# Reordering the forget-gate product and the first two projections at the start of the tensor engine's program

A Trainium2 kernel in raw Bass, reviewed for correctness before it was run.

## The reference

~~~python
import jax, jax.numpy as jnp
from jax import lax
import numpy as np
D_MODEL = 2048
BATCH = 1
SEQ = 512
DEPTH = 1
CHUNK = 64
Q_BLOCK = 128
N_MIXERS = 3
N_HEADS = 4
HEAD_DIM = 256
ATTN_WIDTH = N_HEADS * HEAD_DIM
DIFF_QK_DIM = HEAD_DIM // 2
D_FF = -(-8 * D_MODEL // (3 * 256)) * 256
RMS_EPS = 1e-6
DIFF_EPS = 1e-5
ALIBI_MAX_EXP = 8.0
HI = lax.Precision.HIGHEST
kernel_name = "chunk_causal_hybrid_fox_stickbreak_diffattn"
def _rmsnorm(x, g, eps=RMS_EPS):
    xf = x.astype(jnp.float32)
    y = xf * lax.rsqrt(jnp.mean(xf * xf, axis=-1, keepdims=True) + eps)
    return (y * g.astype(jnp.float32)).astype(x.dtype)
def _heads(a):
    b, s, _ = a.shape
    return a.reshape(b, s, N_HEADS, -1).transpose(0, 2, 1, 3)
def _merge_heads(o):
    b, h, s, dv = o.shape
    return o.transpose(0, 2, 1, 3).reshape(b, s, h * dv)
def _positions(t0, L):
    t = t0 + jnp.arange(Q_BLOCK, dtype=jnp.int32)
    kpos = jnp.arange(L, dtype=jnp.int32)
    return t, kpos
def _forgetting_attention(h, w_in, b_f, w_out):
    b, s, _ = h.shape
    A = ATTN_WIDTH
    proj = h @ w_in
    q = _heads(proj[..., :A]) * (HEAD_DIM ** -0.5)
    k = _heads(proj[..., A:2 * A])
    v = _heads(proj[..., 2 * A:3 * A])
    f_logit = proj[..., 3 * A:].astype(jnp.float32) + b_f.astype(jnp.float32)
    cum = jnp.cumsum(jax.nn.log_sigmoid(f_logit), axis=1).transpose(0, 2, 1)
    outs = []
    for t0 in range(0, s, Q_BLOCK):
        L = t0 + Q_BLOCK
        t, kpos = _positions(t0, L)
        logits = (jnp.einsum('bhqd,bhkd->bhqk', q[:, :, t0:L], k[:, :, :L]).astype(jnp.float32)
                  + cum[:, :, t0:L, None] - cum[:, :, None, :L])
        mask = kpos[None, :] <= t[:, None]
        p = jax.nn.softmax(jnp.where(mask, logits, -jnp.inf), axis=-1)
        outs.append(jnp.einsum('bhqk,bhkd->bhqd', p.astype(v.dtype), v[:, :, :L]))
    return _merge_heads(jnp.concatenate(outs, axis=2)) @ w_out
def _stick_breaking_attention(h, w_in, w_out):
    b, s, _ = h.shape
    A = ATTN_WIDTH
    proj = h @ w_in
    q = _heads(proj[..., :A]) * (HEAD_DIM ** -0.5)
    k = _heads(proj[..., A:2 * A])
    v = _heads(proj[..., 2 * A:])
    upper = jnp.tril(jnp.ones((Q_BLOCK, Q_BLOCK), jnp.float32), -1)
    outs = []
    for t0 in range(0, s, Q_BLOCK):
        L = t0 + Q_BLOCK
        n = L // Q_BLOCK
        t, kpos = _positions(t0, L)
        z = jnp.einsum('bhqd,bhkd->bhqk', q[:, :, t0:L], k[:, :, :L]).astype(jnp.float32)
        mask = kpos[None, :] < t[:, None]
        lom = jnp.where(mask, jax.nn.log_sigmoid(-z), 0.0)
        lom5 = lom.reshape(b, N_HEADS, Q_BLOCK, n, Q_BLOCK)
        inner = jnp.einsum('bhqnk,kj->bhqnj', lom5, upper, precision=HI)
        later = jnp.tril(jnp.ones((n, n), jnp.float32), -1)
        cross = jnp.einsum('bhqm,mn->bhqn', lom5.sum(-1), later, precision=HI)
        tail = (inner + cross[..., None]).reshape(b, N_HEADS, Q_BLOCK, L)
        a = jnp.where(mask, jnp.exp(jax.nn.log_sigmoid(z) + tail), 0.0)
        outs.append(jnp.einsum('bhqk,bhkd->bhqd', a.astype(v.dtype), v[:, :, :L]))
    return _merge_heads(jnp.concatenate(outs, axis=2)) @ w_out
def _differential_attention(h, w_in, lq1, lk1, lq2, lk2, subln, w_out, lambda_init):
    b, s, _ = h.shape
    A = ATTN_WIDTH
    f32 = jnp.float32
    proj = h @ w_in
    q = proj[..., :A].reshape(b, s, N_HEADS, 2, DIFF_QK_DIM).transpose(3, 0, 2, 1, 4) * (DIFF_QK_DIM ** -0.5)
    k = proj[..., A:2 * A].reshape(b, s, N_HEADS, 2, DIFF_QK_DIM).transpose(3, 0, 2, 1, 4)
    v = _heads(proj[..., 2 * A:])
    lam = (jnp.exp(jnp.sum(lq1.astype(f32) * lk1.astype(f32)))
           - jnp.exp(jnp.sum(lq2.astype(f32) * lk2.astype(f32))) + lambda_init)
    slopes = jnp.exp2(-ALIBI_MAX_EXP * jnp.arange(1, N_HEADS + 1, dtype=f32) / N_HEADS)
    outs = []
    for t0 in range(0, s, Q_BLOCK):
        L = t0 + Q_BLOCK
        t, kpos = _positions(t0, L)
        dist = jnp.abs(t[:, None] - kpos[None, :]).astype(f32)
        bias = -slopes[:, None, None] * dist[None]
        mask = (kpos // CHUNK)[None, :] <= (t // CHUNK)[:, None]
        def probs(qq, kk):
            logits = jnp.einsum('bhqd,bhkd->bhqk', qq[:, :, t0:L], kk[:, :, :L]).astype(f32) + bias
            return jax.nn.softmax(jnp.where(mask, logits, -jnp.inf), axis=-1)
        a = probs(q[0], k[0]) - lam * probs(q[1], k[1])
        outs.append(jnp.einsum('bhqk,bhkd->bhqd', a.astype(v.dtype), v[:, :, :L]))
    o = _rmsnorm(jnp.concatenate(outs, axis=2), subln, DIFF_EPS) * (1.0 - lambda_init)
    return _merge_heads(o) @ w_out
def _swiglu(h, w_gate_up, w_down):
    gu = h @ w_gate_up
    g, u = gu[..., :D_FF], gu[..., D_FF:]
    return (jax.nn.silu(g) * u) @ w_down
def setup_inputs(seed: int = 0) -> dict:
    key = jax.random.key(seed)
    keys = jax.random.split(key, 20)
    D, H, A = D_MODEL, N_HEADS, ATTN_WIDTH
    n_fox = len(range(0, DEPTH, N_MIXERS))
    n_sb = len(range(1, DEPTH, N_MIXERS))
    n_diff = len(range(2, DEPTH, N_MIXERS))
    def nrm(i, shape, scale):
        return jax.random.normal(keys[i], shape, jnp.float32) * scale
    return {
        "x": nrm(0, (BATCH, SEQ, D), 1.0),
        "norm_mix": 1.0 + nrm(1, (DEPTH, D), 0.02),
        "fox_w_in": nrm(2, (n_fox, D, 3 * A + H), D ** -0.5),
        "fox_b_f": 2.0 + nrm(3, (n_fox, H), 0.5),
        "fox_w_out": nrm(4, (n_fox, A, D), A ** -0.5),
        "sb_w_in": nrm(5, (n_sb, D, 3 * A), D ** -0.5),
        "sb_w_out": nrm(6, (n_sb, A, D), A ** -0.5),
        "diff_w_in": nrm(7, (n_diff, D, 3 * A), D ** -0.5),
        "diff_lambda_q1": nrm(8, (n_diff, DIFF_QK_DIM), 0.1),
        "diff_lambda_k1": nrm(9, (n_diff, DIFF_QK_DIM), 0.1),
        "diff_lambda_q2": nrm(10, (n_diff, DIFF_QK_DIM), 0.1),
        "diff_lambda_k2": nrm(11, (n_diff, DIFF_QK_DIM), 0.1),
        "diff_subln": 1.0 + nrm(12, (n_diff, HEAD_DIM), 0.02),
        "diff_w_out": nrm(13, (n_diff, A, D), A ** -0.5),
        "norm_ffn": 1.0 + nrm(14, (DEPTH, D), 0.02),
        "ffn_w_gate_up": nrm(15, (DEPTH, D, 2 * D_FF), D ** -0.5),
        "ffn_w_down": nrm(16, (DEPTH, D_FF, D), D_FF ** -0.5),
        "final_norm": 1.0 + nrm(17, (D,), 0.02),
    }
def reference(x, norm_mix, fox_w_in, fox_b_f, fox_w_out, sb_w_in, sb_w_out,
              diff_w_in, diff_lambda_q1, diff_lambda_k1, diff_lambda_q2, diff_lambda_k2,
              diff_subln, diff_w_out, norm_ffn, ffn_w_gate_up, ffn_w_down, final_norm):
    for i in range(DEPTH):
        kind, j = i % N_MIXERS, i // N_MIXERS
        h = _rmsnorm(x, norm_mix[i])
        if kind == 0:
            y = _forgetting_attention(h, fox_w_in[j], fox_b_f[j], fox_w_out[j])
        elif kind == 1:
            y = _stick_breaking_attention(h, sb_w_in[j], sb_w_out[j])
        else:
            lambda_init = 0.8 - 0.6 * float(np.exp(-0.3 * i))
            y = _differential_attention(h, diff_w_in[j], diff_lambda_q1[j], diff_lambda_k1[j],
                                        diff_lambda_q2[j], diff_lambda_k2[j], diff_subln[j],
                                        diff_w_out[j], lambda_init)
        x = x + y
        h = _rmsnorm(x, norm_ffn[i])
        x = x + _swiglu(h, ffn_w_gate_up[i], ffn_w_down[i])
    return _rmsnorm(x, final_norm)
_drawn_inputs = setup_inputs
def setup_inputs(seed=0):
    import zlib
    import numpy as np
    out = dict(_drawn_inputs(seed))
    spreads = {}
    factors = {'norm_mix': 4.331, 'norm_ffn': 4.0, 'final_norm': 2.822}
    for name, (base, spread) in spreads.items():
        noise = np.random.default_rng([zlib.crc32(name.encode()), seed]).standard_normal(out[name].shape)
        drawn = base * np.exp(spread * noise) if base else spread * noise
        out[name] = __import__('jax').numpy.asarray(drawn.astype(out[name].dtype))
    for name, factor in factors.items():
        out[name] = (out[name] * factor).astype(out[name].dtype)
    return out
~~~

## The kernel before

This version passed the check below.

Parts that the change does not touch are left out, as marked.

~~~python
from contextlib import ExitStack
import concourse.bass as bass
from concourse import mybir
F32 = mybir.dt.float32
F32R = mybir.dt.float32r
ALU = mybir.AluOpType
ACT = mybir.ActivationFunctionType
AX = mybir.AxisListType.X
P = 128
SLAB = 2048
RAW = 3
RING = 2
BANK = 512
RMS_EPS = 1e-6
FLT_MAX = 3.4028234e38
QK, VV = 4, 2
PER_HEAD = QK + VV
PASSES = ((0, 0), (0, 1), (1, 0))
class At:
    def __init__(self, off, per=0, i=0):
        assert per % (RAW * RING) == 0
        self.off, self.per, self.i = off, per, i
# ... lines 23 to 29 left out
def fox_layer(nc, x, norm_mix, w_in, b_f, w_out, norm_ffn, w_gu, w_down, norm_out, out):
    _, S, D = x.shape
    H = b_f.shape[1]
    A = w_out.shape[1]
    HD = A // H
    F = w_down.shape[1]
    NT, ND = S // P, D // P
    NH = HD // P
    NK = A // P
    NC = D // BANK
    OWN = (3, 2, 3)
    G = 4
    GROUPS = F // P // G
    FFN = 3 * G
    SCALE = HD ** -0.5
    FIRST_WO = PER_HEAD * H
    FIRST_FFN = FIRST_WO + 2 * NC
    SLABS = FIRST_FFN + FFN * GROUPS
    TRI = NT * (NT + 1) // 2 * P
# ... lines 49 to 53 left out
    PT_BANKS = len(pt_cols)
# ... lines 55 to 60 left out
    with ExitStack() as ctx:
        def sb(name, shape, dt=F32):
            return ctx.enter_context(nc.sbuf_tensor(name, shape, dt))
        def sem(name):
            return ctx.enter_context(nc.semaphore(name))
# ... lines 66 to 72 left out
        with nc.sbuf_tensor("xres", [P, NT, D], F32) as xres, nc.sbuf_tensor("gain", [P, D], F32) as gain:
# ... lines 74 to 95 left out
        ps = ctx.enter_context(nc.psum_tensor("ps", [P, 8, BANK], F32))
        PROJ = (0, 1)
        PVB = (2, 3)
        SC = (4, 5, 6, 7)
        YB = ((0, 1, 7, 4), (2, 3, 5, 6))
        GU = ((2, 3), (0, 1))
        TP = (SC, YB[0])
# ... lines 103 to 109 left out
        lo_ready = sem("lo_ready")
        slab_used = sem("slab_used")
        const_set = sem("const_set")
        sq_done = sem("sq_done")
# ... lines 114 to 122 left out
        pad_hi = sem("pad_hi")
        pad_lo = sem("pad_lo")
        f_done = sem("f_done")
        gate_v = sem("gate_v")
        gate_s = sem("gate_s")
# ... lines 128 to 171 left out
        def wait_used(eng, at):
            n = at.off
            if n < FIRST_WO:
                eng.wait_ge(slab_used, at.per * at.i + (n + 1))
            elif n < FIRST_FFN:
                cb, second = divmod(n - FIRST_WO, 2)
                if second:
                    eng.wait_ge(y_done, NT * (cb + 1))
                else:
                    eng.wait_ge(slab_used, FIRST_WO + cb + 1)
            else:
                j = n - FIRST_FFN
                if j < 2 * G:
                    eng.wait_ge(slab_used, (2 * G) * at.i + (FIRST_WO + NC + j + 1))
                else:
                    eng.wait_ge(y_done, (NT * NC) * at.i + (NT * NC + NT * (j - 2 * G + 1)))
# ... lines 188 to 190 left out
        def _(sp):
            def load(at, view, source, first=False):
                if not first:
                    sp.wait_ge(lo_ready, at.count(1 - RAW))
                sp.dma_start(view, source).then_inc(raw_in[at.raw], 16)
            def tile_of(at, cols):
                return raw[:, at.raw, :].rearrange("p (k n) -> p k n", n=cols)
            def load_head(h):
                at = At(0, PER_HEAD, h)
                for j in range(PER_HEAD):
                    a = at.plus(j)
                    col = h * HD + ((j // NH) * A + (j % NH) * P)
                    load(a, tile_of(a, P), w_in_v[:, :, bass.ds(col, P)],
                         first=isinstance(h, int) and j < RAW)
            for tb in range(NT):
                sp.dma_start(xres[:, tb, :], x_v[:, tb, :]).then_inc(x_in[tb], 16)
                if tb == 0:
                    sp.dma_start(gain[:], norm_mix.rearrange("a d -> (a d)").partition_broadcast(P)
                                 ).then_inc(gain_in, 16)
            with nc.allow_non_contiguous_dma(reason="the gate's four columns"):
                sp.dma_start(wf[:], w_in_v[:, :, 3 * A:3 * A + H]).then_inc(wf_in, 16)
            sp.dma_start(bf_all[:], b_f.rearrange("a h -> (a h)").partition_broadcast(P)).then_inc(bf_in, 16)
# ... lines 213 to 275 left out
        CONSTS = 9
        @block.scalar
        def _(act):
            def split_hi(at, first=False):
                act.wait_ge(raw_in[at.raw], at.landed())
                if not first:
                    wait_used(act, at.plus(-RING))
                nc.scalar.activation(split[0][:, at.ring, :], raw[:, at.raw, :], ACT.Copy).then_inc(hi_ready, 1)
# ... lines 284 to 317 left out
            def take_qk(h, at, j):
                wait_used(act, at.plus(j))
                nc.scalar.activation(qk[j // NH][0][:, j % NH, :], ps[:, PROJ[j % 2], :], ACT.Copy,
                                     scale=SCALE if j < NH else 1.0).then_inc(qk_hi, 1)
            def head(at, h, before=None):
# ... lines 323 to 340 left out
                for j in range(VV):
                    wait_used(act, at.plus(QK + j))
                    nc.scalar.activation(vT[:, j, :], ps[:, PROJ[j % 2], :], ACT.Copy).then_inc(v_taken, 1)
                    if j == 0:
                        split_hi(at.plus(6))
# ... lines 346 to 356 left out
            for r in range(4):
                nc.scalar.activation(pad(0)[:, :, r::32], wf[:], ACT.Copy).then_inc(pad_hi, 1)
            split_hi(At(0), first=True)
            take_hT(0, NT - 1)
            split_hi(At(1), first=True)
            act.wait_ge(gate_v, 1)
            nc.scalar.activation(tmp[:, 1, :], tmp[:, 0, :], ACT.Abs).then_inc(gate_s, 1)
# ... lines 364 to 433 left out
        def _(dve):
# ... lines 435 to 487 left out
            def take_qk(h, j):
                dve.wait_ge(qk_hi, QK * h + (j + 1))
                hi, lo = (part[:, j % NH, :] for part in qk[j // NH])
                nc.vector.scalar_tensor_tensor(lo, ps[:, PROJ[j % 2], :], SCALE if j < NH else 1.0, f32(hi),
                                               ALU.mult, ALU.subtract).then_inc(qk_done, 1)
            def head(at, h, head_col, before=None):
# ... lines 494 to 505 left out
                if not fresh:
                    take_pT(before)
                take_qk(h, 2)
                split_lo(at.plus(4))
                if not fresh:
                    take_o(before)
                take_qk(h, 3)
                split_lo(at.plus(5))
                split_lo(at.plus(6))
            for tb in range(NT):
                normalise(0, tb)
                if tb:
                    take_hT(0, tb - 1)
            for r in range(4):
                dve.wait_ge(pad_hi, r + 1)
                nc.vector.tensor_tensor(pad(1)[:, :, r::32], wf[:], f32(pad(0)[:, :, r::32]),
                                        ALU.subtract).then_inc(pad_lo, 1)
            split_lo(At(0))
            take_hT(0, NT - 1)
            split_lo(At(1))
            nc.vector.reduce_sum(head_of[:], rows[:], AX).then_inc(stat, 1)
            nc.vector.reduce_sum(row_of[:, 0:4], rows[:].rearrange("p h r -> p r h"), AX).then_inc(stat, 1)
            dve.wait_ge(stat, 2)
            nc.vector.tensor_scalar(row_of[:, 6:8], row_of[:, 2:4], -1.0, None, ALU.mult).then_inc(stat, 1)
            nc.vector.tensor_tensor(row_of[:, 4:5], row_of[:, 0:1], row_of[:, 1:2], ALU.add).then_inc(stat, 1)
            nc.vector.tensor_tensor(row_of[:, 5:6], row_of[:, 2:3], row_of[:, 3:4], ALU.add).then_inc(stat, 1)
            z, soft, logs, cum, mixed = tmp[:, 0, :], tmp[:, 3, :], tmp[:, 1, :], tmp[:, 2, :], tmp[:, 3, :]
            dve.wait_ge(bf_in, 16)
            nc.vector.tensor_tensor(bf_all[:], bf_all[:], head_of[:], ALU.mult).then_inc(stat, 1)
            dve.wait_ge(stat, 6)
            nc.vector.reduce_sum(bf[:], bf_all[:], AX).then_inc(stat, 1)
            dve.wait_ge(stat, 7)
            dve.wait_ge(f_done, 1)
            nc.vector.tensor_scalar(z, ps[:, SC[0], :], bf[:, 0:1], None, ALU.add).then_inc(gate_v, 1)
            dve.wait_ge(gate_s, 3)
            nc.vector.scalar_tensor_tensor(logs, z, 0.0, soft, ALU.min, ALU.subtract).then_inc(gate_v, 1)
            dve.wait_ge(gate_v, 2)
            nc.vector.memset(z, 1.0).then_inc(gate_v, 1)
            dve.wait_ge(gate_v, 3)
            nc.vector.tensor_tensor_scan(cum, z, logs, 0.0, ALU.mult, ALU.add).then_inc(gate_v, 1)
            dve.wait_ge(gate_v, 4)
            nc.vector.tensor_copy(decay_h[:], cum).then_inc(gate_v, 1)
            dve.wait_ge(gate_v, 5)
            nc.vector.tensor_tensor(logs, cum, f32(decay_h[:]), ALU.subtract).then_inc(gate_v, 1)
            dve.wait_ge(stat, 5)
            nc.vector.tensor_scalar(mixed, f32(decay_h[:]), row_of[:, 0:1], row_of[:, 5:6], ALU.mult,
                                    ALU.add).then_inc(gate_v, 1)
            nc.vector.tensor_scalar(z, f32(decay_h[:]), row_of[:, 6:7], row_of[:, 4:5], ALU.mult,
                                    ALU.add).then_inc(gate_v, 1)
            dve.wait_ge(gate_v, 8)
            nc.vector.scalar_tensor_tensor(decay_t[:], logs, row_of[:, 1:2], mixed, ALU.mult,
                                           ALU.add).then_inc(gate_v, 1)
            nc.vector.scalar_tensor_tensor(decay_s[:], logs, row_of[:, 7:8], z, ALU.mult,
                                           ALU.add).then_inc(gate_v, 1)
            dve.wait_ge(gate_v, 10)
            head(At(0, PER_HEAD, 0), 0, head_of[:, 0:1])
            with dve.Fori(1, H) as h:
                head(At(0, PER_HEAD, h), h, head_of[:, bass.ds(h, 1)], before=h - 1)
            wo = At(FIRST_WO)
            split_lo(wo.plus(1))
            softmax(H - 1)
            take_v(H - 1)
            take_pT(H - 1)
            take_o(H - 1)
            def add(count, cb, bank, tb):
                dve.wait_ge(y_done, count)
                part = xres[:, tb, cb * BANK:(cb + 1) * BANK]
                nc.vector.tensor_tensor(part, ps[:, bank, :], part, ALU.add).then_inc(added, 1)
            split_lo(wo.plus(2))
            for cb in range(NC - 1):
                dve.wait_ge(x_in[cb], 32)
                for tb in range(NT):
                    add(NT * cb + tb + 1, cb, YB[cb % 2][tb], tb)
                split_lo(wo.plus(2 * cb + 3))
                split_lo(wo.plus(2 * cb + 4))
            cb = NC - 1
            dve.wait_ge(x_in[cb], 32)
            for tb in range(NT):
                add(NT * cb + tb + 1, cb, YB[cb % 2][tb], tb)
                if tb >= 1:
                    normalise(1, tb - 1)
                if tb >= 2:
                    take_hT(1, tb - 2)
            normalise(1, NT - 1)
            take_hT(1, NT - 2)
            split_lo(wo.plus(2 * NC + 1))
            take_hT(1, NT - 1)
            def ffn(g, last=False):
                at = At(FIRST_FFN, FFN, g)
                for f in range(G):
                    split_lo(at.plus(2 * f + 2))
                    dve.wait_ge(silu_done, G * g + (f + 1))
                    wait_used(dve, at.plus(2 * f + 1))
                    a = tmp[:, 2 + f % 2, :]
                    nc.vector.tensor_tensor(a, ps[:, GU[f % 2][1], :], tmp[:, f % 2, :],
                                            ALU.mult).then_inc(a_done, 1)
                    dve.wait_ge(a_hi, G * g + (f + 1))
                    nc.vector.tensor_tensor(oT[1][:, f, :], a, f32(oT[0][:, f, :]),
                                            ALU.subtract).then_inc(a_ready, 1)
                    split_lo(at.plus(2 * f + 3))
                for cb in range(NC):
                    for tb in range(NT):
                        add((NT * NC) * g + (NT * (NC + cb) + tb + 1), cb, SC[tb], tb)
                        if last and cb == NC - 1 and tb:
                            normalise(2, tb - 1)
                    if not (last and cb >= NC - 2):
                        split_lo(at.plus(2 * G + 2 + cb))
            with dve.Fori(0, GROUPS - 1) as g:
                ffn(g)
            ffn(GROUPS - 1, last=True)
            normalise(2, NT - 1)
        @block.tensor
        def _(pe):
            def products(bank, stationary, moving, tiles, first=True, last=True):
                for t in tiles:
                    for sp, mp in PASSES:
                        ins = nc.tensor.matmul(bank, stationary(sp, t), moving(mp, t),
                                               start=first and t == tiles[0] and (sp, mp) == PASSES[0],
                                               stop=last and t == tiles[-1] and (sp, mp) == PASSES[-1])
                return ins
            def turn(norm, tb):
                for q in range(4):
                    n = 4 * NT * norm + 4 * tb + q
                    wait_normalised(pe, norm, tb, q)
                    if tb:
                        pe.wait_ge(hT_done, n - 3)
                    for c in range(4):
                        ins = nc.tensor.transpose(ps[:, TP[norm][q], c * P:(c + 1) * P],
                                                  tmp[:, q, c * P:(c + 1) * P], ident[:])
                    ins.then_inc(h_turned, 1)
            ALL = slice(0, S)
            EARLY, LATE = slice(0, S // 2), slice(S // 2, S)
            def project(at, bank, tokens=ALL):
                pe.wait_ge(lo_ready, at.count(1))
                return products(ps[:, bank, tokens], lambda part, k: slab(split, at, part, k, P),
                                lambda part, k: hT[part][:, k, tokens], range(ND))
            def scores(h):
                pe.wait_ge(decay_ready, h + 1)
                pe.wait_ge(qk_done, QK * h + QK)
                for tb in range(NT):
                    t, keys = slice(tb * P, (tb + 1) * P), (tb + 1) * P
                    bank = ps[:, SC[tb], 0:keys]
                    products(bank, lambda part, d: qk[0][part][:, d, t], lambda part, d: qk[1][part][:, d, 0:keys],
                             range(NH), last=False)
                    nc.tensor.matmul(bank, decay_t[:, t], decay_h[:, 0:keys], start=False,
                                     stop=True).then_inc(s_done, 1)
            def turn_v(h):
                pe.wait_ge(v_taken, VV * h + VV)
                for b in range(2):
                    for tb in (2 * b, 2 * b + 1):
                        for d in range(NH):
                            col = (tb % 2) * HD + d * P
                            ins = nc.tensor.transpose(ps[:, PVB[b], col:col + P], vT[:, d, tb * P:(tb + 1) * P],
                                                      ident[:])
                    ins.then_inc(vt_done, 1)
            def turn_p(h):
                pe.wait_ge(p_ready, NT * h + NT)
                for b in range(PT_BANKS):
                    for s in (s for s in pt_at if pt_at[s][0] == b):
                        for tb in range(s, NT):
                            col = pt_at[s][1] + (tb - s) * P
                            ins = nc.tensor.transpose(ps[:, SC[b], col:col + P],
                                                      tmp_row(tb)[:, s * P:(s + 1) * P], ident[:])
                    ins.then_inc(pt_done, 1)
            def weigh_v(h):
                pe.wait_ge(v_ready, 2 * h + 2)
                for n, s in enumerate(pt_at):
                    b, col = pt_at[s]
                    pe.wait_ge(pt_ready, PT_BANKS * h + (b + 1))
                    for d in range(NH):
                        ins = products(ps[:, PVB[d], s * P:S], lambda part, k: v[part][:, k, d * P:(d + 1) * P],
                                       lambda part, k: pT[part][:, b * BANK + col:b * BANK + col + S - k * P],
                                       [s], first=n == 0, last=n == NT - 1)
                        if n == NT - 1:
                            ins.then_inc(pv_done, 1)
            def head(at, h, before=None):
                fresh = before is None
                if not fresh:
                    scores(before)
                    pe.wait_ge(v_taken, VV * h - 1)
                    project(at, PROJ[0]).then_inc(slab_used, 1)
                    turn_v(before)
                    project(at.plus(1), PROJ[1]).then_inc(slab_used, 1)
                    turn_p(before)
                pe.wait_ge(qk_done, QK * h + 1)
                project(at.plus(2), PROJ[0]).then_inc(slab_used, 1)
                if not fresh:
                    weigh_v(before)
                for j in range(3, PER_HEAD):
                    pe.wait_ge(qk_done, QK * h + (j - 1))
                    project(at.plus(j), PROJ[j % 2]).then_inc(slab_used, 1)
            pe.wait_ge(const_set, CONSTS)
            padded = [pad(0), pad(1)]
            def gate(tokens):
                return products(ps[:, SC[0], tokens], lambda part, k: padded[part][:, k, :],
                                lambda part, k: hT[part][:, k, tokens], range(ND))
            for tb in range(NT):
                turn(0, tb)
            pe.wait_ge(hT_done, 4 * (NT // 2))
            first = At(0)
            project(first, PROJ[0], EARLY)
            project(first.plus(1), PROJ[1], EARLY)
            pe.wait_ge(hT_done, 4 * NT)
            pe.wait_ge(pad_lo, 4)
            project(first, PROJ[0], LATE).then_inc(slab_used, 1)
            project(first.plus(1), PROJ[1], LATE).then_inc(slab_used, 1)
            gate(ALL).then_inc(f_done, 1)
            head(At(0, PER_HEAD, 0), 0)
            with pe.Fori(1, H) as h:
                head(At(0, PER_HEAD, h), h, before=h - 1)
            wo = At(FIRST_WO)
            def mix(cb, tb, tiles, first=False, last=False):
                at = wo.plus(2 * cb)
                return products(ps[:, YB[cb % 2][tb], :], lambda part, k: oT[part][:, k, tb * P:(tb + 1) * P],
                                lambda part, k: slab(split, at.plus(k // 4), part, k % 4, BANK),
                                tiles, first=first, last=last)
            h = H - 1
            scores(h)
            pe.wait_ge(v_taken, VV * H)
            pe.wait_ge(lo_ready, wo.count(2))
            pe.wait_ge(o_ready, NH * h)
            early, late = range(0, NH * h), range(NH * h, NK)
            mix(0, 0, early, first=True)
            mix(0, 1, early, first=True)
            turn_v(h)
            turn_p(h)
            mix(0, 2, early, first=True)
            weigh_v(h)
            mix(0, 3, early[:4], first=True).then_inc(slab_used, 1)
            mix(0, 3, early[4:])
            pe.wait_ge(o_ready, NH * H)
            for tb in range(NT):
                ins = mix(0, tb, late, last=True)
                ins.then_inc(y_done, 1)
            for cb in range(1, NC):
                for part in range(2):
                    pe.wait_ge(lo_ready, wo.plus(2 * cb + part).count(1))
                    for tb in range(NT):
                        if part == 0 and cb >= 2:
                            pe.wait_ge(sq_done, NT + NT * (cb - 2) + tb + 1)
                        if part == 1 and cb == NC - 1 and tb == NT - 1:
                            turn(1, 0)
                        ins = mix(cb, tb, range(4 * part, 4 * part + 4), first=part == 0, last=part == 1)
                        if part == 1:
                            ins.then_inc(y_done, 1)
                    if part == 0:
                        ins.then_inc(slab_used, 1)
            def ffn(g, first=False):
                at = At(FIRST_FFN, FFN, g)
                if first:
                    turn(1, 1)
                    turn(1, 2)
                    pe.wait_ge(hT_done, 4 * NT + 4 * (NT // 2))
                    project(at, 2, EARLY)
                    turn(1, 3)
                    project(at.plus(1), 3, EARLY)
                    pe.wait_ge(hT_done, 4 * NT * 2)
                    project(at, 2, LATE).then_inc(slab_used, 1)
                    project(at.plus(1), 3, LATE).then_inc(slab_used, 1)
                for f in range(1 if first else 0, G):
                    if f >= 2:
                        pe.wait_ge(a_ready, G * g + (f - 1))
                    for up in range(2):
                        project(at.plus(2 * f + up), GU[f % 2][up]).then_inc(slab_used, 1)
                def down(cb, tb, tiles, first=True, last=True):
                    a = at.plus(2 * G + cb)
                    return products(ps[:, SC[tb], :], lambda part, k: oT[part][:, k, tb * P:(tb + 1) * P],
                                    lambda part, k: slab(split, a, part, k, BANK), tiles, first=first, last=last)
                def bank_free(cb, tb):
                    pe.wait_ge(added, (NT * NC) * g + (NT * (NC + cb - 1) + tb + 1))
                pe.wait_ge(a_ready, G * g + (G - 1))
                pe.wait_ge(lo_ready, at.plus(2 * G).count(1))
                for tb in range(2):
                    bank_free(0, tb)
                    down(0, tb, range(G - 1), last=False)
                pe.wait_ge(a_ready, G * g + G)
                for tb in range(2):
                    down(0, tb, [G - 1], first=False).then_inc(y_done, 1)
                for cb in range(NC):
                    pe.wait_ge(lo_ready, at.plus(2 * G + cb).count(1))
                    for tb in range(NT):
                        if cb or tb >= 2:
                            bank_free(cb, tb)
                            down(cb, tb, range(G)).then_inc(y_done, 1)
            ffn(0, first=True)
            with pe.Fori(1, GROUPS) as g:
                ffn(g)
_INS = ["x", "norm_mix", "fox_w_in", "fox_b_f", "fox_w_out", "norm_ffn", "ffn_w_gate_up", "ffn_w_down", "final_norm"]
def kernel(**inputs):
    import numpy as _np
    import concourse.bacc as _bacc
    from concourse import mybir as _mybir
    from concourse.bass_utils import run_bass_kernel_spmd as _run
    nc = _bacc.Bacc("TRN2", target_bir_lowering=False, num_devices=1)
    arrays, args = {}, []
    for name in _INS:
        a = _np.ascontiguousarray(inputs[name])
        arrays[f"in_{name}_dram"] = a
        args.append(nc.dram_tensor(f"in_{name}_dram", a.shape, _mybir.dt.from_np(a.dtype), kind="ExternalInput").ap())
    shape = tuple(inputs["x"].shape)
    args.append(nc.dram_tensor("out_0_dram", shape, _mybir.dt.float32, kind="ExternalOutput").ap())
    fox_layer(nc, *args)
    r = _run(nc, [arrays], core_ids=[0])
    return r.results[0]["out_0_dram"]
~~~

## The change

The forget gate's chain (log-sigmoid, scan, decay factors) is long and runs on ScalarE and VectorE, and it cannot begin until `f_done`. This version splits the gate product into an early and a late half of the tokens and puts each half ahead of the matching half of the first projection. The first half can then run before all of `hT` is ready, and `f_done` rises before the rest of the projections. The second slab is now projected in one piece over all tokens, after the gate.

~~~diff
--- before.py
+++ after.py
@@ -702,15 +702,15 @@
             for tb in range(NT):
                 turn(0, tb)
             pe.wait_ge(hT_done, 4 * (NT // 2))
             first = At(0)
+            pe.wait_ge(pad_lo, 4)
+            gate(EARLY)
             project(first, PROJ[0], EARLY)
-            project(first.plus(1), PROJ[1], EARLY)
             pe.wait_ge(hT_done, 4 * NT)
-            pe.wait_ge(pad_lo, 4)
+            gate(LATE).then_inc(f_done, 1)
             project(first, PROJ[0], LATE).then_inc(slab_used, 1)
-            project(first.plus(1), PROJ[1], LATE).then_inc(slab_used, 1)
-            gate(ALL).then_inc(f_done, 1)
+            project(first.plus(1), PROJ[1]).then_inc(slab_used, 1)
             head(At(0, PER_HEAD, 0), 0)
             with pe.Fori(1, H) as h:
                 head(At(0, PER_HEAD, h), h, before=h - 1)
             wo = At(FIRST_WO)
~~~

## The check

The check is the build for the chip, then a run in the instruction-level simulator with its race detector on. The run must end, and the outputs must be finite and agree with the reference within bounds. The ways it can end:

A. it passes
B. a data race: two accesses to the same memory (SBUF, PSUM or DRAM) that nothing orders, a PSUM bank conflict among them
C. a semaphore race: a wait that different increments can meet, or an increment or clear that is not ordered with a wait and can change what the wait sees
D. deadlock or hang: instructions wait on each other for ever, whether the build finds the cycle, the simulator stops, or the run times out
E. NaN or inf turns up in an output or on the way
F. wrong values: finite, but they differ from the reference by more than the check allows
G. a read of memory that was never written or still holds another tile's data, or an access out of bounds
H. the build refuses the kernel: no space, an operand or instruction that the hardware rules do not allow, or a check of the builder such as low-precision accumulation
I. the chip stops the program with an error

## The review, before the run

Only the PE stream changed, so the question is what PE may now do earlier than before.

**Bank 4 (`SC[0]`), the least trusted place.** `gate` writes `ps[:, SC[0], tokens]`, which is bank 4. The first normalisation's transposes use the same banks: `TP = (SC, YB[0])`, and `turn(0, tb)` writes `ps[:, TP[norm][q], c * P:(c + 1) * P]`. So `turn(0, 3)` with q = 0 fills all 512 columns of bank 4. ScalarE and VectorE empty it in `take_hT(0, NT - 1)`.

The old code ran `gate(ALL)` after `pe.wait_ge(hT_done, 4 * NT)`, that is 16, so every transpose had been taken. The new `gate(EARLY)` follows three things:
- `turn`'s own waits. With n = 4·tb + q the wait is n − 3, so tb = 3, q = 3 waits for 12. That proves tb = 0..2 were taken and says nothing of tb = 3.
- `pe.wait_ge(hT_done, 4 * (NT // 2))`, that is 8, already implied by the 12.
- `pe.wait_ge(pad_lo, 4)`. VectorE issues the `pad_lo` operations, then `split_lo(At(0))`, and only then `take_hT(0, NT - 1)`. ScalarE likewise runs its `pad_hi` copies and `split_hi(At(0), first=True)` before its `take_hT(0, NT - 1)`.

Freeing bank 4 of the tb = 3, q = 0 transpose needs `hT_done` >= 13. Nothing before `gate(EARLY)` asks for it.

The first matmul of `gate(EARLY)` therefore writes columns 0:256 of bank 4 while the reads of that tile are pending, and no semaphore orders the two. The timing is also bad. After `pad_lo` reaches 4, VectorE has a 2048-element `split_lo` to do before its read, while PE can start at once. The overwritten columns hold c = 0 and 1 of the last 128 tokens, so `hT` would take gate sums for them. The Trainium skill's PSUM page adds that a TensorE write and another engine's access to one bank and quadrant at the same time are a collision.

The early projection was safe at this point because it writes `PROJ` banks 0 and 1, which `turn(0, …)` never uses. The gate's bank does not share that property.

**Accumulation flags.** `gate(EARLY)` and `gate(LATE)` each set start on their first pass. The late start clears written-bits of bank 4 after the early group has stopped, and the data stays. The old EARLY/LATE projections relied on the same thing. Safe.

**`gate(LATE)`.** It follows `hT_done` >= 16, and program order puts it after the early half. `f_done` still rises once, and VectorE waits for 1 before reading the bank. Safe.

**Operands.** `gate(EARLY)` reads `hT` tokens 0:256, covered by `hT_done` >= 8, and `padded`, covered by `const_set` and `pad_lo` >= 4. Safe.

**Slab counts.** `slab_used` still rises by one for the first slab and then one for the second. The order is unchanged, so `wait_used` sees the same values. `project(first.plus(1), PROJ[1])` covers all 512 columns with one start and waits on `lo_ready` itself. Safe.

**Deadlock.** `pad_lo` needs `wf` and ScalarE's `pad_hi`. Neither waits on PE beyond the transposes already issued. `split_lo(At(1))` waits on nothing that PE now delays. Of PE, `take_hT(0, 3)` needs only `h_turned`. No cycle.

**Build and numerics.** Shapes and dtypes match those the early projection already used, and the three passes are the same.

The missing order on bank 4 should be reported by the race detector. Without it the result would be wrong values.

A 3%, B 90%, C 1%, D 1%, E 1%, F 3%, G 1%, H 0%, I 0%.

Forecast: B

## The result

The version failed with a data race.

~~~text
PsumBankConflict: PSUM bank conflict (core 0): PE WRITE(ps) and the earlier Activation READ(ps) both use PSUM bank 4, partitions 0-31, and nothing orders them: the earlier instruction is Activation instruction #26 and engine PE is only synchronized with Activation instructions through #24. Two engines may not access one 2048-byte PSUM bank within the same 32-partition quadrant at the same time, reads included and whether or not their bytes overlap (here partitions 0-127 on Activation and 0-127 on PE): the bank is one single-ported RAM per partition and the hardware does not arbitrate. On trn2 the NEFF runs to completion and NRT reports TRAINIUM_NC_ERROR_TYPE_PSUM_COLLISION (NRT_EXEC_COMPLETED_WITH_ERR, code 1004), a colliding read can return corrupted data and a colliding Activation or DVE write is mostly dropped; measured for every pairing of a PE write, an Activation read or write and a DVE read or write in one block, clean across quadrants and across banks. Order the two with a semaphore wait, or put them on different banks. (neuron-cc's scheduler fences such pairs, in a pass concourse does not run; Tile serializes the accesses to each PSUM bank.)
Prior Instruction I-469 : ACT Activation wait:S[h_turned]>=13 out=[dt.float32r@hT_hi_set+384:[[8192, 128], [512, 4], [1, 128]]] in=[dt.float32@ps_set+2048:[[4096, 128], [1, 512]], 0, 1, 0] func=ActivationFunctionType.Copy  update:S[hT_hi]++1
Current Instruction I-1741 :  PE Matmult wait:S[pad_lo]>=4 out=[dt.float32@ps_set+2048:[[4096, 128], [1, 256]]] in=[dt.float32r@hT_hi_set:[[8192, 128], [1, 256]], dt.float32r@oT_hi_set:[[4096, 128], [1, 128]]] start_tensor_calc=True stop_tensor_calc=False tile_size=(128, 128) tile_position=(0, 0) 
~~~

## The repair

A later version passed the same check. Against the failing version:

~~~diff
--- before.py
+++ after.py
@@ -90,18 +90,19 @@
         pairs = sb("pairs", [P, 2])
         var = sb("var", [P, NT])
         rstd = sb("rstd", [P, NT])
         negmax = sb("negmax", [P, NT])
         rowsum = sb("rowsum", [P, NT])
         rinv = sb("rinv", [P, NT])
         ps = ctx.enter_context(nc.psum_tensor("ps", [P, 8, BANK], F32))
         PROJ = (0, 1)
         PVB = (2, 3)
+        GATE = PVB[0]
         SC = (4, 5, 6, 7)
         YB = ((0, 1, 7, 4), (2, 3, 5, 6))
         GU = ((2, 3), (0, 1))
         TP = (SC, YB[0])
         x_in = [sem(f"x_in{i}") for i in range(NT)]
         gain_in = sem("gain_in")
         wf_in = sem("wf_in")
         bf_in = sem("bf_in")
         raw_in = [sem(f"raw_in{i}") for i in range(RAW)]
@@ -530,19 +531,19 @@
             nc.vector.tensor_tensor(row_of[:, 4:5], row_of[:, 0:1], row_of[:, 1:2], ALU.add).then_inc(stat, 1)
             nc.vector.tensor_tensor(row_of[:, 5:6], row_of[:, 2:3], row_of[:, 3:4], ALU.add).then_inc(stat, 1)
             z, soft, logs, cum, mixed = tmp[:, 0, :], tmp[:, 3, :], tmp[:, 1, :], tmp[:, 2, :], tmp[:, 3, :]
             dve.wait_ge(bf_in, 16)
             nc.vector.tensor_tensor(bf_all[:], bf_all[:], head_of[:], ALU.mult).then_inc(stat, 1)
             dve.wait_ge(stat, 6)
             nc.vector.reduce_sum(bf[:], bf_all[:], AX).then_inc(stat, 1)
             dve.wait_ge(stat, 7)
             dve.wait_ge(f_done, 1)
-            nc.vector.tensor_scalar(z, ps[:, SC[0], :], bf[:, 0:1], None, ALU.add).then_inc(gate_v, 1)
+            nc.vector.tensor_scalar(z, ps[:, GATE, :], bf[:, 0:1], None, ALU.add).then_inc(gate_v, 1)
             dve.wait_ge(gate_s, 3)
             nc.vector.scalar_tensor_tensor(logs, z, 0.0, soft, ALU.min, ALU.subtract).then_inc(gate_v, 1)
             dve.wait_ge(gate_v, 2)
             nc.vector.memset(z, 1.0).then_inc(gate_v, 1)
             dve.wait_ge(gate_v, 3)
             nc.vector.tensor_tensor_scan(cum, z, logs, 0.0, ALU.mult, ALU.add).then_inc(gate_v, 1)
             dve.wait_ge(gate_v, 4)
             nc.vector.tensor_copy(decay_h[:], cum).then_inc(gate_v, 1)
             dve.wait_ge(gate_v, 5)
@@ -691,19 +692,19 @@
                 project(at.plus(2), PROJ[0]).then_inc(slab_used, 1)
                 if not fresh:
                     weigh_v(before)
                 for j in range(3, PER_HEAD):
                     pe.wait_ge(qk_done, QK * h + (j - 1))
                     project(at.plus(j), PROJ[j % 2]).then_inc(slab_used, 1)
             pe.wait_ge(const_set, CONSTS)
             padded = [pad(0), pad(1)]
             def gate(tokens):
-                return products(ps[:, SC[0], tokens], lambda part, k: padded[part][:, k, :],
+                return products(ps[:, GATE, tokens], lambda part, k: padded[part][:, k, :],
                                 lambda part, k: hT[part][:, k, tokens], range(ND))
             for tb in range(NT):
                 turn(0, tb)
             pe.wait_ge(hT_done, 4 * (NT // 2))
             first = At(0)
             pe.wait_ge(pad_lo, 4)
             gate(EARLY)
             project(first, PROJ[0], EARLY)
             pe.wait_ge(hT_done, 4 * NT)
~~~

## Which parts matter

Each of these was run through the same check:

- only the part of the repair at lines 99 to 99 (from `SC = (4, 5, 6, 7)`) of the failing version: failed with a data race, as before
- the repair without its part at lines 539 to 539 (from `nc.vector.tensor_scalar(z, ps[:, SC[0], :], bf[:, 0:1], None, ALU.add)`) of the failing version: gave wrong values ("output 0 (1, 512, 2048): relative error 7.481e-01 (under 2e-2 is asked for); farthest at (0, 231, 1056): -8.390203475952148 for 6.962386131286621")
- the repair without its part at lines 700 to 700 (from `return products(ps[:, SC[0], tokens], lambda part, k: padded[part][:, `) of the failing version: failed with a data race, as before

## Why

**The fault.** The new code puts `gate(EARLY)` right after `pe.wait_ge(pad_lo, 4)`. That call writes `ps[:, SC[0], tokens]`, and `SC = (4, 5, 6, 7)`, so it writes bank 4. The first normalisation's transposes land in the same banks, because `TP = (SC, YB[0])`. Bank 4 therefore still holds the q = 0 transposes of the last token tile until they have been copied out.

**What PE has waited for by then.**
- In `turn`, `pe.wait_ge(hT_done, n - 3)` with n = 4·tb + q reaches 12 at tb = 3, q = 3. That covers tiles 0 to 2 only.
- `pe.wait_ge(hT_done, 4 * (NT // 2))` asks for 8, which is already implied.
- `pad_lo` at 4 follows VectorE's fourth subtraction, which waits for `pad_hi` at 4. That reaches ScalarE only as far as its fourth `pad_hi` copy.

ScalarE's code after that copy is `split_hi(At(0), first=True)` and then `take_hT(0, NT - 1)`.

**How the message follows.** PE is synchronized with Activation through #24, and the conflicting read is #26. That fits #24 as the last `pad_hi` copy, #25 as the split and #26 as the first read of `take_hT(0, NT - 1)`.

The printed operands confirm the read. It waits for `h_turned>=13`, which is 4·3 + 0 + 1. It takes 512 columns from `ps_set+2048`, which is bank 4, and writes `hT_hi_set+384`, where token 384 starts tile 3. The PE instruction waits for `pad_lo>=4` and writes 256 columns from the same offset. It is the first matmul of `gate(EARLY)`.

The old code waited for `hT_done` at 16 before `gate(ALL)`, so every tile had been taken.

**The repair.** It sets `GATE = PVB[0]`, bank 2, which `turn(0, ...)` never uses.
- Line 700 moves the PE write and removes the race. Without it, the run failed with the race as before.
- Line 539 moves VectorE's read to match. Without it no race was reported, but values were wrong (relative error 7.481e-01). VectorE then read bank 4, to which the gate no longer wrote.
- Line 99 only defines the name. Alone, it left the race in place. The other two lines need it, though leaving it out was not run.

This is a cure rather than a silencing: the two accesses no longer share a bank. The new bank is also safe later. PE's next use of bank 2 is `turn_v`, which comes after PE has waited on `qk_done`. VectorE's `take_qk` raises that semaphore after its gate read.

Keeping bank 4 and adding `pe.wait_ge(hT_done, 13)` before `gate(EARLY)` should also order the pair (not run). It would hold PE back until the q = 0 part of that tile, which is what bank 4 holds, has been taken.

**What is not settled.** The body of `take_hT` is left out, so VectorE's own read of bank 4 is not visible, and the tool names only the Activation read. No run shows whether the failing version's numbers were damaged.

## On a chip

Yes, if the two accesses overlap in time. The Trainium skill's PSUM page says that a TensorE write meeting a ScalarE read in one bank and quadrant raises a collision error (status 1004) and that colliding reads mostly get wrong data. If the write came first, `hT` would take gate sums by the code itself; how the two would fall in time on a chip is not shown.

## The review in hindsight

The review was right, and it named the bank, the tile and the missing wait. The deciding step was to work out `turn`'s wait: "the wait is n − 3, so tb = 3, q = 3 waits for 12", and then to follow `pad_lo` back to code that both ScalarE and VectorE run before `take_hT(0, NT - 1)`. The tool's `h_turned>=13` and `pad_lo>=4` match that account.

One claim is neither confirmed nor refuted by the run. "The timing is also bad" and "`hT` would take gate sums for them" say that PE would overtake VectorE's read. The tool calls the Activation read the earlier access and says nothing of VectorE's, so no overwrite is shown. The report rests on the missing order alone. The remark was about VectorE's `split_lo` and read, while the reported partner is ScalarE's read.

## What to carry to other kernels

When a product is moved ahead of a wait, look up what its output bank held before and which wait proved that bank empty. A wait that covers the input operands need not cover the output bank. Neighbouring early work may be safe only because it writes other banks. If the product is moved to another bank instead, move its writer and its reader together, and check the new bank's earlier and later users in the same way: one run here that moved only the writer gave wrong values, with no race reported.
